# A change to a kernel

A Trainium2 kernel in Tile. Each change is traced through the code before it is run; then its result is given, and at the end why.

## The inputs

From the reference program:

~~~python
D_MODEL = 1024
BATCH = 1
SEQ = 2048
DEPTH = 2
DEC_BATCH = 1
DEC_SEQ = 64
PAST_LEN = 1024
CHUNK = 64
Q_BLOCK = 128
ROPE_THETA = 500000.0
RMS_EPS = 1e-6
NEG_INF = -1e30
N_AB_LAYERS = (DEPTH + 1) // 2
N_C_LAYERS = DEPTH // 2
A_HEADS = 8
A_NOPE = 64
A_ROPE = 32
A_QK = A_NOPE + A_ROPE
A_V = 64
A_Q_RANK = 384
A_KV_RANK = 256
A_WIDTH = A_HEADS * A_V
A_SCALE = A_QK ** -0.5
B_HEADS = 8
B_HEAD_DIM = 64
B_WIDTH = B_HEADS * B_HEAD_DIM
B_PAST_CHUNKS = 8
B_BAND = B_PAST_CHUNKS * CHUNK
B_MAX_REL = 128
B_SCALE = B_HEAD_DIM ** -0.5
C_HEADS = 16
C_KV_HEADS = 2
C_GROUP = C_HEADS // C_KV_HEADS
C_HEAD_DIM = 64
C_WIDTH = C_HEADS * C_HEAD_DIM
C_WINDOW = 128
C_PAST_CHUNKS = C_WINDOW // CHUNK
C_ROT = C_HEAD_DIM // 4
C_SCALE = C_HEAD_DIM ** -0.5
AB_SIZES = (A_Q_RANK, A_KV_RANK, A_ROPE, A_WIDTH, B_WIDTH, B_WIDTH, B_WIDTH, B_WIDTH)
AB_IN = A_Q_RANK + A_KV_RANK + A_ROPE + A_WIDTH + 4 * B_WIDTH
C_IN = 2 * C_WIDTH + 2 * C_KV_HEADS * C_HEAD_DIM
~~~

The reference program's inputs, by name, type and shape:

~~~text
x_prompt: float32 [1, 2048, 1024]
x_sample: float32 [1, 64, 1024]
cache_a_ckv: float32 [1, 1, 1024, 256]
cache_a_krope: float32 [1, 1, 1024, 32]
cache_b_k: float32 [1, 1, 512, 8, 64]
cache_b_v: float32 [1, 1, 512, 8, 64]
cache_c_k: float32 [1, 1, 128, 2, 64]
cache_c_v: float32 [1, 1, 128, 2, 64]
ab_pre_norm: float32 [1, 1024]
ab_post_norm: float32 [1, 1024]
ab_w_in: float32 [1, 1024, 3232]
ab_q_norm: float32 [1, 384]
ab_kv_norm: float32 [1, 256]
ab_w_uq: float32 [1, 384, 768]
ab_w_ukv: float32 [1, 256, 1024]
ab_rel_bias: float32 [1, 8, 257]
ab_w_out: float32 [1, 1024, 1024]
c_pre_norm: float32 [1, 1024]
c_post_norm: float32 [1, 1024]
c_w_in: float32 [1, 1024, 2304]
c_sinks: float32 [1, 16]
c_w_out: float32 [1, 1024, 1024]
~~~

## The kernel

This version passes the check below. Parts that the changes do not touch are left out, as marked.

~~~python
from contextlib import ExitStack
import concourse.bass as bass
import concourse.tile as tile
from concourse import mybir
from concourse._compat import with_exitstack
F32 = mybir.dt.float32
F32R = mybir.dt.float32r
I32 = mybir.dt.int32
AF = mybir.ActivationFunctionType
ALU = mybir.AluOpType
AX = mybir.AxisListType
PSUM = bass.MemoryType.PSUM
DRAM = bass.MemoryType.DRAM
SEQ, DS, PAST, DM = 2048, 64, 1024, 1024
T = SEQ + DS
TK = T + PAST
EPS = 1e-6
NEG = -1e30
A_SCALE = 96 ** -0.5
KT = DM // 128
CHUNKS = [(0, 384), (384, 384), (768, 256), (1024, 384), (1408, 384), (1792, 320)]
HALVES = [CHUNKS[:3], CHUNKS[3:]]
HBASE = [0, 1024]
# ... lines 24 to 30 stand in the diff
TERMS = ((0, 0), (0, 1), (1, 0))
def tok_tiles(c0, n):
    r = []
    o = 0
    while o < n:
        w = min(128, n - o)
        r.append((c0 + o, o, w))
        o += w
    return r
def even_split(w, most=512, unit=32):
    nb = -(-w // most)
    u = w // unit
    out = []
    o = 0
    for j in range(nb):
        n = (u // nb + (1 if j < u % nb else 0)) * unit
        out.append((o, n))
# ... lines 48 to 52 left out
def kernel_body(ctx, tc, a, o, upto=5):
# ... lines 54 to 61 left out
    sG = scratch("sG", [1024, T])
    sQA = [scratch(f"sQA{i}", [512, T]) for i in range(2)]
    sQR = [scratch(f"sQR{i}", [8, 32, T]) for i in range(2)]
    sKA = [scratch(f"sKA{i}", [512, TK]) for i in range(2)]
    sKR = scratch("sKR", [128, TK])
    sVA = scratch("sVA", [8, SEQ, 128])
    sVS = scratch("sVS", [PAST + DS, 512])
    sQB = [scratch(f"sQB{i}", [512, SEQ]) for i in range(2)]
    sKB = [scratch(f"sKB{i}", [512, SEQ]) for i in range(2)]
    sVB = scratch("sVB", [8, SEQ, 128])
    sM = scratch("sM", [512, T])
    sMB = scratch("sMB", [512, T])
    sH = scratch("sH", [T, 1024])
    sKC = scratch("sKC", [128, 2, 2, T])
    sVC = scratch("sVC", [17 * 128, 256])
    sQC = [scratch(f"sQC{i}", [16, 64, T]) for i in range(2)]
    sGC = scratch("sGC", [1024, T])
    const = ctx.enter_context(tc.tile_pool(name="const", bufs=1))
    ident = const.tile([128, 128], F32, name="ident")
    qbs = const.tile([128, 4, DS], F32, name="qbs")
    kbs = const.tile([128, 4, DS], F32, name="kbs")
    vbs = const.tile([DS, 512], F32, name="vbs")
    small = ctx.enter_context(tc.tile_pool(name="small", bufs=4))
    def pools(st, side):
        def pool(name, bufs, space=None):
            if space is not None:
                return st.enter_context(tc.tile_pool(name=name, bufs=bufs, space=space, reuse_waits="tile"))
            return st.enter_context(tc.tile_pool(name=name, bufs=bufs, side=side, reuse_waits="tile"))
# ... lines 90 to 113 left out
    def copy(out, in_):
        nc.scalar.activation(out, in_, AF.Copy)
# ... lines 116 to 137 left out
    def norm_chunk(px, raw, xin, pt, src, g_pre, c0, n, start=None):
        X = px.tile([128, 2, KT, 384], F32R, name="X")
        tiles = tok_tiles(c0, n)
# ... lines 141 to 144 left out
        for i, (t0, off, r) in enumerate(tiles):
# ... lines 146 to 149 left out
            xs.append(x)
# ... lines 151 to 153 left out
        for i, (t0, off, r) in enumerate(tiles):
            x = xs[i]
            nc.vector.scalar_tensor_tensor(x[:r], x[:r], y[:r, i:i + 1], g_pre[:r], op0=ALU.mult, op1=ALU.mult)
            for k0 in range(0, KT, 4):
                p = pt.tile([128, 4, 128], F32, name="pt")
                for k in range(4):
                    nc.tensor.transpose(p[:, k, :r], x[:r, (k0 + k) * 128:(k0 + k + 1) * 128], ident[:r, :r])
                hi = X[:, 0, k0:k0 + 4, off:off + r]
                copy(hi, p[:, :, :r])
                lo_of(X[:, 1, k0:k0 + 4, off:off + r], p[:, :, :r], hi)
        return X
    def phase1():
        with ExitStack() as st:
# ... lines 167 to 175 left out
            def first_loads():
                load_row(g_pre, a["ab_pre_norm"])
                dma(ident, a["ident"])
# ... lines 179 to 182 left out
            def x_chunk(c0, n):
                return norm_chunk(px, raw, xin, pt, lambda t0, r: a["x_prompt"][t0:t0 + r] if t0 < SEQ else a["x_sample"],
                                  g_pre, c0, n, first_loads if c0 == 0 else None)
            def v_out(ps, r, t0, vs_row, h0, nh, sV):
                e = ev.tile([128, 4, 2, 64], F32R, name="ev")
                pv = ps[:r].rearrange("p (h d) -> p h d", d=64)
                copy(e[:r, :nh, 0, :], pv)
# ... lines 190 to 192 left out
            def ukv(W, cT, c_off, col0, n, vrow=None):
                for j in range(4):
                    for o0, w in even_split(n, 512, 64):
# ... lines 196 to 200 left out
                        copy(hi[:, :w], p[:, :w])
# ... lines 202 to 204 left out
            def ukv_v(W, cT, c_off, t0, r, vrow):
# ... lines 206 to 210 left out
                else:
                    e = ev.tile([128, 512], F32, name="ev")
                    copy(e[:r], p[:r])
                    dma(sVS[vrow:vrow + r], e[:r])
            def kr_stack(p, r, e, off):
                copy(e[:, off:off + r], p[:, :r])
                lo_of(e[64:128, off:off + r], p[64:128, :r], e[64:128, off:off + r])
            def latent_T(c, r, cT, off, nk):
                p = pt.tile([128, 4, 128], F32, name="pt")
                for k in range(nk):
                    nc.tensor.transpose(p[:, k, :r], c[:r, k * 128:(k + 1) * 128], ident[:r, :r])
                hi = cT[:, 0, :nk, off:off + r]
                copy(hi, p[:, :nk, :r])
                lo_of(cT[:, 1, :nk, off:off + r], p[:, :nk, :r], hi)
            def ckv(W, X, c0, n, cT, base):
                krs = ev.tile([128, 512], F32R, name="ev")
                for t0, off, r in tok_tiles(c0, n):
# ... lines 228 to 247 left out
                    dst_c, dst_k = (o[2], o[3]) if t0 < SEQ else (o[8], o[9])
                    q0 = t0 if t0 < SEQ else 0
# ... lines 250 to 253 left out
                    nc.tensor.transpose(p2[:, :r], k4[:r].rearrange("p a b c -> p (a b c)"), ident[:r, :r])
                    kr_stack(p2, r, krs, off)
                dma(sKR[:, c0:c0 + n], f(krs[:, :n]))
            def cached(W):
                for half in range(2):
                    cT = lat.tile([128, 2, 2, 512], F32R, name="lat")
                    krs = ev.tile([128, 512], F32R, name="ev")
                    for i in range(4):
# ... lines 262 to 269 left out
                        nc.tensor.transpose(p2, k4.rearrange("p a b -> p (a b)"), ident)
                        kr_stack(p2, 128, krs, i * 128)
                    dma(sKR[:, T + half * 512:T + half * 512 + 512], f(krs))
                    ukv(W, cT, 0, T + half * 512, 512)
                    for i in range(4):
                        ukv_v(W, cT, i * 128, None, 128, DS + half * 512 + i * 128)
# ... lines 276 to 305 left out
            def rot_store(x1, x2, cs, n, c0, dst, d0, hd):
# ... lines 307 to 311 left out
                for i, op in ((0, ALU.subtract), (1, ALU.add)):
# ... lines 313 to 316 left out
                    copy(hi[:, :n], u[:, :n])
                    nc.gpsimd.tensor_tensor(lo[:, :n], u[:, :n], hi[:, :n], op=ALU.subtract)
                    for x, q in ((0, hi), (1, lo)):
                        dma(dst[x][:, d0 + i * hd:d0 + (i + 1) * hd, c0:c0 + n], f(q[:, :n]))
            def vb(W, X, c0, n, h0):
                for t0, off, r in tok_tiles(c0, n):
                    p = pm.tile([128, 512], F32, name="pm")
                    mm3(p[:r, :256], lambda x, k: X[:, x, k, off:off + r], lambda y, k: W[:, y, k, :], KT)
                    if t0 < SEQ:
                        v_out(p[:, :256], r, t0, None, h0, 4, sVB)
                    else:
                        copy(vbs[:, h0 * 64:h0 * 64 + 256], p[:r, :256])
                    if SEQ - 512 <= t0 < SEQ:
                        e = ev.tile([128, 256], F32, name="ev")
                        copy(e, p[:, :256])
                        dma(o[5][t0 - SEQ + 512:t0 - SEQ + 640, h0 * 64:h0 * 64 + 256], e)
            def rows_out(p, w, row0, dst, c0):
                pass
            def fs(W, X, jj, c0, n, kind, j):
# ... lines 336 to 343 left out
                m = min(n, SEQ - c0)
# ... lines 345 to 348 left out
                if kind == "k" and c0 + n > SEQ - 512:
                    s0 = max(c0, SEQ - 512)
                    e = ev.tile([128, 512], F32, name="ev")
                    copy(e[:, :n - (s0 - c0)], p[:, s0 - c0:n])
                    for t0, off, r in tok_tiles(s0, c0 + n - s0):
                        p2 = po.tile([128, 128], F32, name="po")
                        nc.tensor.transpose(p2[:r], e[:, off:off + r], ident)
                        e2 = ev.tile([128, 512], F32, name="ev")
                        copy(e2[:r, :128], p2[:r])
                        if t0 < SEQ:
                            dst = o[4][t0 - SEQ + 512:t0 - SEQ + 512 + r]
# ... lines 360 to 367 left out
            def fs_piece(chunks, col, specs, after=None):
                W = load_w(pw, raw, w_in[:, col:col + 128 * len(specs)], KT, 128 * len(specs), SLOT)
                for i, c in enumerate(chunks):
                    if c not in Xs:
                        build_x(c)
                    for jj, (kind, j) in enumerate(specs):
# ... lines 374 to 377 left out
            for hf in range(2):
# ... lines 379 to 389 left out
                for t0, off, r in tok_tiles(hb, HLEN[hf]):
                    ukv_v(W, cT, off, t0, r, 0 if t0 >= SEQ else None)
# ... lines 392 to 397 left out
                fs_piece(chunks, 1440, kinds[6:9])
                W = load_w(pw, raw, a["w_uq"], 3, 768, SLOT)
                uq(W, qT, hb, chunks)
                for h0 in (0, 4):
                    W = load_w(pw, raw, w_in[:, 2208 + h0 * 64:2208 + h0 * 64 + 256], KT, 256, SLOT)
                    for c in chunks:
                        vb(W, Xs[c], c[0], c[1], h0)
                fs_piece(chunks, 2720, [("g", 4), ("g", 5)])
                fs_piece(chunks, 2976, [("g", 6), ("g", 7)])
                fs_piece(chunks, 1824, kinds[9:12], HALVES[1] if hf == 0 else None)
            dma(o[11][448:512], vbs)
            for src, dst in ((a["cache_b_k"], o[10]), (a["cache_b_v"], o[11])):
                dma(dst[0:448], src[64:512])
    def phase2():
        with ExitStack() as st:
            pool = pools(st, "right")
            one, qp, hd = pool("one2", 1), pool("qp2", 3), pool("hd", 2)
            ot, sc, ppt, pp = pool("ot", 2), pool("sc", 3), pool("ppt", NPT2), pool("pp", 3)
            ps_s, ps_t, ps_o = pool("ps_s", 4, space=PSUM), pool("ps_t", 3, space=PSUM), pool("ps_o", 1, space=PSUM)
            KR = one.tile([128, TK], F32R, name="KR")
            mask = one.tile([128, 576], F32, name="mask")
            nc.gpsimd.memset(mask, 0.0)
            nc.gpsimd.memset(mask[0:64, 512:576], NEG)
            def load_head(h):
                H = K()
                H.h = h
                H.PT = {}
                r0 = h * 64
                H.KA = hd.tile([128, TK], F32R, name="KA")
                H.V = hd.tile([128, 16, 128], F32R, name="V")
                for c0, c1 in ((0, 1024), (1024, TK)):
                    for half in range(2):
                        dma(f(H.KA[half * 64:half * 64 + 64, c0:c1]), sKA[half][r0:r0 + 64, c0:c1])
# ... lines 431 to 434 left out
                H.VS = hd.tile([128, 9, 64], F32, name="VS")
                dma(H.VS[:, 0:8], sVS[0:1024, r0:r0 + 64].rearrange("(b p) x -> p b x", p=128))
                dma(H.VS[:64, 8], sVS[1024:1088, r0:r0 + 64])
                return H
            def load_q(H, q0, n):
                Q = qp.tile([128, 3, 256], F32R, name="Q")
# ... lines 441 to 447 left out
            class Unit:
                def __init__(self, h, i, step):
                    self.h, self.i, self.step = h, i, step
                    self.H = heads[h]
                    self.sample = i == "s"
                    rs = state[h // 2][1]
                    if self.sample:
                        self.r, self.k0, self.w = DS, SEQ, DS + PAST
                        self.Q, self.qo = load_q(self.H, SEQ, DS), 0
                        self.rsum = rs[:DS, 16, h % 2:h % 2 + 1]
# ... lines 458 to 463 left out
                    self.parts = even_split(self.w)
                    self.nb = len(self.parts)
# ... lines 466 to 468 left out
                def score(self, j):
                    o0, n = self.parts[j]
# ... lines 471 to 476 left out
                    if last and not self.sample:
# ... lines 478 to 483 left out
                def exp(self, j):
                    if j == 0:
                        self.se = sc.tile([128, 4], F32, name="se", bufs=6) if self.nb > 1 else None
                    o0, n = self.parts[j]
                    r = self.r
                    if self.po == 0 and j == 0:
                        self.step.P = pp.tile([128, 2048], F32, name="P")
                    self.P = self.step.P[:, self.po:self.po + self.w]
                    acc = self.rsum if self.nb == 1 else self.se[:r, j:j + 1]
                    nc.scalar.activation(self.P[:r, o0:o0 + n], self.s.pop(j)[:r, :n], AF.Exp, bias=self.m[:r, 6:7],
                                         accum_out=acc)
                def sums(self):
                    if self.nb > 1:
                        nc.gpsimd.tensor_tensor(self.rsum, self.se[:self.r, 0:1], self.se[:self.r, 1:2], op=ALU.add)
                        for j in range(2, self.nb):
                            nc.gpsimd.tensor_tensor(self.rsum, self.rsum, self.se[:self.r, j:j + 1], op=ALU.add)
                def groups(self):
                    return [] if self.sample else list(range(0, self.i + 1, 4))
                def turn(self, b0):
                    i, e = self.i, self.i % 2
                    if e == 0:
                        self.H.PT[b0] = ppt.tile([128, 2, 4, 256], F32R, name="PT")
                    elif b0 not in self.H.PT:
                        self.H.PT[b0] = ppt.tile([128, 2, 4, 256], F32R, name="PT")
                        nc.gpsimd.memset(f(self.H.PT[b0][:, :, 0, 0:128]), 0.0)
                    PT = self.H.PT[b0]
                    cnt = min(4, i + 1 - b0)
                    t = ps_t.tile([128, 4, 128], F32, name="t")
                    for b in range(cnt):
                        nc.tensor.transpose(t[:, b], self.P[:, (b0 + b) * 128:(b0 + b + 1) * 128], ident)
                    es = slice(e * 128, e * 128 + 128)
                    copy(PT[:, 0, :cnt, es], t[:, :cnt])
                    def low():
                        lo_of(PT[:, 1, :cnt, es], t[:, :cnt], PT[:, 0, :cnt, es])
                        if e == 0 and cnt < 4:
                            nc.gpsimd.memset(f(PT[:, :, cnt, es]), 0.0)
                        if e == 1:
                            avq.append((self.h, i, b0, cnt, PT))
# ... lines 522 to 528 stand in the diff
                H = heads[h]
                if b0 == 0 and i % 4 == 1:
                    accs[h] = ps_o.tile([128, 2, 256], F32, name="acc")
                acc = accs[h]
                for b in range(cnt):
                    for x in range(2):
                        nc.tensor.matmul(acc[:, (i // 2) % 2], H.V[:, b0 + b], PT[:, x, b], start=(b0 + b == 0 and x == 0),
                                         stop=(b0 + b == i and x == 1))
                if b0 + cnt == i + 1 and i % 4 == 3:
                    OT = state[h // 2][0]
                    orow = slice((h % 2) * 64, (h % 2) * 64 + 64)
                    def evac():
                        tbm = sc.tile([64, 512], F32, name="tbm", bufs=2)
                        copy(tbm, acc[64:128].rearrange("p a q -> p (a q)"))
                        nc.vector.tensor_tensor(OT[orow, (i - 3) * 128:(i + 1) * 128],
                                                acc[0:64].rearrange("p a q -> p (a q)"), tbm, op=ALU.add)
                        if h % 2 == 1:
                            extra.append(lambda: finish(h // 2, *state[h // 2], i - 3))
                    late.append(evac)
# ... lines 548 to 566 stand in the diff
                ri = sc.tile([128, 4, 2], F32, name="ri", bufs=2)
                nc.vector.reciprocal(ri[:, :nb], rs[:, b0:b0 + nb])
                G = ot.tile([128, 512], F32, name="G")
                dma(G[:, :c1 - c0], sG[hp * 128:hp * 128 + 128, c0:c1])
                rb = sc.tile([128, 4, 2, 64], F32, name="rb", bufs=1)
                nc.gpsimd.tensor_copy(rb[:, :nb], ri[:, :nb, :, None].to_broadcast([128, nb, 2, 64]))
                def rest():
                    p = ps_t.tile([128, 4, 128], F32, name="t")
                    for b in range(nb):
                        nc.tensor.transpose(p[:, b], rb[:, b].rearrange("p a b -> p (a b)"), ident)
                    pv = p.rearrange("p b q -> p (b q)")
                    nc.vector.tensor_mul(OT[:, c0:c1], OT[:, c0:c1], pv[:, :c1 - c0])
                    nc.gpsimd.tensor_tensor(OT[:, c0:c1], OT[:, c0:c1], G[:, :c1 - c0], op=ALU.mult)
                    dma(sM[hp * 128:hp * 128 + 128, c0:c1], OT[:, c0:c1])
                extra.append(rest)
            heads, state = {}, {}
            steps = []
            for h in range(8):
                for blocks in ([0, 1, 2, 3], [4, 5], [6, 7], [8], [9], [10], [11], [12], [13], [14], [15], ["s"]):
                    steps.append((h, blocks))
            def open_step(st_):
                h, blocks = st_
                if blocks[0] == 0:
                    if h == 0:
                        heads[0] = load_head(0)
                    if h % 2 == 0:
                        state[h // 2] = (ot.tile([128, T], F32, name="OT"), sc.tile([128, 17, 2], F32, name="rsum", bufs=2))
                        nc.gpsimd.memset(state[h // 2][1][:, 16], 1.0)
                if blocks[0] == 9 and h < 7:
                    heads[h + 1] = load_head(h + 1)
                step = K()
                step.w = 0
                return [Unit(h, i, step) for i in blocks]
            cur = open_step(steps[0])
            with tc.manual_schedule(engines={mybir.EngineType.PE, mybir.EngineType.DVE, mybir.EngineType.Activation}):
                for u in cur:
                    for j in range(u.nb):
# ... lines 604 to 652 stand in the diff
        sv = src.rearrange("(k p) c -> p k c", p=128)
        for k in range(KT):
            R = wk.tile([128, DM], F32, name="z", bufs=2)
            dma(R, sv[:, k])
            yield
            copy(W[:, 0, k], R)
            nc.gpsimd.tensor_tensor(W[:, 1, k], R, W[:, 0, k], op=ALU.subtract)
            if k % 2:
                yield
        J.loaded = True
    def out_proj(bank, wk, M, W, r, res, g_post):
        z = wk.tile([128, DM], F32, name="z", bufs=2)
        ss = small.tile([128, 2], F32, name="ss2")
        sq = wk.tile([128, 512], mybir.dt.bfloat16, name="sq", bufs=1)
        for c in range(2):
            cs = slice(c * 512, c * 512 + 512)
            p = bank()
            for k in range(KT):
                for t, (x, y) in enumerate(TERMS):
# ... lines 672 to 674 left out
            copy(z[:r, cs], p[:r])
# ... lines 676 to 691 left out
    def projections(J, wk, W, g_post, put):
        while True:
# ... lines 694 to 696 left out
            MM, x, t0, r = J.ready.pop(0)
            while len(J.tails.q) >= 2:
# ... lines 699 to 705 left out
    def jobs(banks):
# ... lines 707 to 713 left out
        def pump(rate):
            J.credit = min(J.credit + rate, rate + 1)
            while J.credit > 0 and next(J.proj):
# ... lines 717 to 723 left out
    class Fill:
        def __init__(self):
            self.q = []
        def add(self, g):
            self.q.append(g)
        def pump(self, n):
            while n > 0 and self.q:
# ... lines 731 to 733 left out
                except StopIteration:
                    self.q.pop(0)
# ... lines 736 to 742 left out
    def phase3():
        with ExitStack() as st:
            pool = pools(st, "left")
            hd, one, ppt, pp = pool("hd3", 2), pool("one3", 1), pool("ppt3", 1), pool("pp3", 3)
# ... lines 747 to 749 left out
            ps_o, ps_p = pool("ps_o3", 1, space=PSUM), pool("ps_p3", 1, space=PSUM)
            J = jobs([(ps_p, "proj")])
            bias = one.tile([128, 8, 640], F32, name="bias")
            def build_bias():
                E = scratch("sE", [8, 768])
                e8 = pp.tile([128, 640], F32, name="P")
# ... lines 756 to 762 left out
                for h in range(8):
                    b = pp.tile([128, 640], F32, name="P")
# ... lines 765 to 768 left out
                    copy(bias[:, h].rearrange("p (c n) -> p c n", c=2), p[:, :, :320])
# ... lines 770 to 773 left out
            for i in range(NPT):
                PT = ppt.tile([128, 2, 6, 256], F32R, name=f"PT{i}")
                nc.gpsimd.memset(f(PT[:, :, 0, 128:256]), 0.0)
                nc.gpsimd.memset(f(PT[:, :, 5, 0:128]), 0.0)
                PTs.append(PT)
            turn = [0]
            def load_head(quad, h):
                H = K()
                q0 = quad * 512
                H.b0 = max(0, quad * 4 - 4)
                nk = (quad * 4 + 4 - H.b0) * 128
                r0 = h * 64
                H.Q = hd.tile([128, 2, 512], F32R, name="Q")
                H.K = hd.tile([128, 1024], F32R, name="K")
                H.V = hd.tile([128, 8, 128], F32R, name="V")
                for half in range(2):
                    for s in range(2):
                        dma(f(H.Q[half * 64:half * 64 + 64, s]), sQB[half ^ s][r0:r0 + 64, q0:q0 + 512])
                    dma(f(H.K[half * 64:half * 64 + 64, :nk]), sKB[half][r0:r0 + 64, H.b0 * 128:H.b0 * 128 + nk])
                dma(f(H.V[:, :nk // 128]), sVB[h, H.b0 * 128:H.b0 * 128 + nk].rearrange("(b p) x -> p b x", p=128))
                return H
            class Unit:
                def __init__(self, quad, h, j):
                    self.quad, self.h, self.j = quad, h, j
                    if j == 0:
                        heads[quad, h] = load_head(quad, h)
                        if h % 2 == 0:
                            OTs[quad, h // 2] = (ot.tile([128, 512], F32, name="OT"),
                                                 sc.tile([128, 16, 2], F32, name="rsum", bufs=2))
# ... lines 803 to 811 left out
                def score(self):
                    H, w = self.H, self.w
                    parts = even_split(w)
                    self.nb, self.n = nb, n = len(parts), parts[0][1]
                    s = self.s = ps_s.tile([128, 2, 512], F32, name="s")
                    q = self.j * 128
                    k0 = (self.lo - H.b0) * 128
# ... lines 819 to 826 left out
                def exp(self):
                    nb, n = self.nb, self.n
                    self.P = pp.tile([128, 640], F32, name="P")
                    nc.scalar.activation(self.P[:, :self.w].rearrange("p (c n) -> p c n", c=nb), self.s[:, :nb, :n], AF.Exp,
                                         bias=self.m[:, 1:2], accum_out=self.rsum)
# ... lines 832 to 834 left out
                def turn(self, g):
                    b0, nb = g
                    e = self.i % 2
                    if e == 0 and b0 == 0:
                        self.H.PT = PTs[turn[0] % NPT]
                        turn[0] += 1
                    PT = self.PT = self.H.PT
                    s0 = self.lo - self.base + self.off + b0
                    t = ps_t.tile([128, 4, 128], F32, name="t")
                    for b in range(nb):
                        nc.tensor.transpose(t[:, b], self.P[:, (b0 + b) * 128:(b0 + b) * 128 + 128], ident)
                    hi = PT[:, 0, s0:s0 + nb, e * 128:e * 128 + 128]
                    copy(hi, t[:, :nb])
                    return lambda: lo_of(PT[:, 1, s0:s0 + nb, e * 128:e * 128 + 128], t[:, :nb], hi)
                def av(self, half):
                    nblk, off = self.nblk, self.off
                    if half == 0 and self.j == 1:
                        accs[self.quad, self.h] = ps_o.tile([128, 2, 256], F32, name="acc")
                    acc = accs[self.quad, self.h][:, self.j // 2]
                    for b in range(half * (nblk // 2), nblk // 2 if half == 0 else nblk):
                        for x in range(2):
                            nc.tensor.matmul(acc, self.H.V[:, self.base - self.H.b0 + b], self.PT[:, x, off + b],
                                             start=(b == 0 and x == 0), stop=(b == nblk - 1 and x == 1))
                def out(self):
                    OT, rs = OTs[self.quad, self.h // 2]
                    acc = accs.pop((self.quad, self.h))
                    h = self.h
                    tbm = sc.tile([64, 512], F32, name="tbm", bufs=2)
                    copy(tbm, acc[64:128].rearrange("p a q -> p (a q)"))
                    nc.vector.tensor_tensor(OT[(h % 2) * 64:(h % 2) * 64 + 64], acc[0:64].rearrange("p a q -> p (a q)"), tbm,
                                            op=ALU.add)
                    if h % 2 == 1:
                        J.side.add(finish(h // 2, OT, rs, self.quad * 512, 512, [self.quad * 4 + d for d in range(4)], h == 7))
            def finish(hp, OT, rs, t0, n, blocks, last=False):
                nb = len(blocks)
                ri = sc.tile([128, 4, 2], F32, name="ri", bufs=2)
                nc.vector.reciprocal(ri[:, :nb], rs[:, blocks[0]:blocks[0] + nb])
                G = ot.tile([128, 512], F32, name="G")
                dma(G[:, :n], sG[512 + hp * 128:640 + hp * 128, t0:t0 + n])
                rb = sc.tile([128, 4, 2, 64], F32, name="rb", bufs=1)
                copy(rb[:, :nb], ri[:, :nb, :, None].to_broadcast([128, nb, 2, 64]))
                yield
                yield
                p = ps_t.tile([128, 512], F32, name="t")
                for b in range(nb):
                    nc.tensor.transpose(p[:, b * 128:b * 128 + 128], rb[:, b].rearrange("p a b -> p (a b)"), ident)
                nc.vector.tensor_mul(OT[:, :n], OT[:, :n], p[:, :n])
                nc.gpsimd.tensor_tensor(OT[:, :n], OT[:, :n], G[:, :n], op=ALU.mult)
                dma(sMB[hp * 128:hp * 128 + 128, t0:t0 + n], OT[:, :n])
                if last:
                    for d in range(0, n, 128):
                        J.load.add(token_tile(t0 + d, min(128, n - d)))
            def token_tile(t0, r):
# ... lines 888 to 891 left out
                dma(x[:r], a["x_prompt"][t0:t0 + r] if t0 < SEQ else a["x_sample"])
                yield
                yield
                while J.made - J.done >= 2:
# ... lines 896 to 898 left out
                copy(MM[:, 0, :, :r], M[:, :, :r])
# ... lines 900 to 902 left out
                J.ready.append((MM, x, t0, r))
            def sample():
                rs = sc.tile([128, 1, 2], F32, name="rss", bufs=2)
                nc.gpsimd.memset(rs, 1.0)
                for hp in range(4):
                    KS = hd.tile([128, 576], F32, name="KS", bufs=1)
                    kc = hd.tile([128, 2, 512], F32, name="kc", bufs=1)
                    dma(kc[:, 0].rearrange("p (b c) -> p b c", b=4),
                        a["cache_b_k"][:, hp * 128:hp * 128 + 128].rearrange("(b p) c -> p b c", p=128))
                    VS = kc[:, 1].rearrange("p (b c) -> p b c", b=4)
                    dma(VS, a["cache_b_v"][:, hp * 128:hp * 128 + 128].rearrange("(b p) c -> p b c", p=128))
                    yield
                    t = ps_t.tile([128, 4, 128], F32, name="t")
                    for b in range(4):
                        nc.tensor.transpose(t[:, b], kc[:, 0, b * 128:b * 128 + 128], ident)
                    copy(KS[:, 0:512], t.rearrange("p b c -> p (b c)"))
                    nc.gpsimd.tensor_copy(KS[:, 512:576], kbs[:, hp])
                    OT = ot.tile([128, DS], F32, name="OTs", bufs=1)
                    for hh in range(2):
# ... lines 922 to 932 left out
                        P = pp.tile([128, 640], F32, name="P")
                        nc.scalar.activation(P[:64, :576].rearrange("p (c n) -> p c n", c=2), s[:64, :, :288], AF.Exp,
# ... lines 935 to 937 left out
                        for b in range(5):
                            kk = 128 if b < 4 else 64
                            nc.tensor.transpose(t[:kk, b], P[:64, b * 128:b * 128 + kk], ident[:64, :64])
                        PT = sc.tile([128, 5, 64], F32, name="PTs", bufs=1)
                        copy(PT[:, 0:4], t[:, 0:4])
                        copy(PT[:64, 4], t[:64, 4])
                        yield
                        acc = ps_t.tile([128, 512], F32, name="t")
                        for b in range(5):
                            V = VS[:, b, hr] if b < 4 else vbs[:, h * 64:h * 64 + 64]
                            nc.tensor.matmul(acc[:64, :64], V, PT[:128 if b < 4 else 64, b], start=(b == 0), stop=(b == 4))
                        copy(OT[hr, :64], acc[:64, :64])
                    yield
                    J.side.add(finish(hp, OT, rs, SEQ, DS, [0], hp == 3))
            units = [(quad, h, j) for quad in range(4) for h in range(8) for j in range(4)]
            heads, OTs, accs = {}, {}, {}
            cur = Unit(*units[0])
# ... lines 955 to 957 left out
            with tc.manual_schedule(engines=ORDERED):
                build_bias()
                us = {0: cur, 1: Unit(*units[1])}
                us[0].score()
                us[0].exp()
                us[1].score()
                J.samp.add(sample())
                J.load.add(load_wout(J, W, wk, a["ab_w_out"]))
                avs, late = [], None
                for n in range(len(units)):
                    cur = us.pop(n)
                    if n + 1 in us:
                        us[n + 1].exp()
# ... lines 971 to 973 left out
                    lows, gs = [], cur.groups()
                    for q in range(2):
                        J.pump(RATE3 / 3)
                        if q < len(gs):
                            lows.append(cur.turn(gs[q]))
                    if avs:
                        v, half = avs.pop(0)
                        v.av(half)
                        if half and v.j == 3:
                            late = v.out
                    J.pump(RATE3 / 3)
                    for fn in lows:
                        fn()
                    if late:
                        late()
                        late = None
                    if cur.j % 2 == 1:
                        avs += [(cur, 0), (cur, 1)]
                    J.rest()
                for v, half in avs:
                    v.av(half)
                v.out()
                J.banks += [(ps_t, "t"), (ps_o, "acc")]
                while J.done < 17:
# ... lines 998 to 1001 left out
    def phase4():
        with ExitStack() as st:
# ... lines 1004 to 1012 left out
            def k_stack(kt, r, dst, off):
                p = pt.tile([128, 2, 128], F32, name="pt")
                for g in range(2):
                    nc.tensor.transpose(p[:, g, :r], kt[:r, g].rearrange("p a d -> p (a d)"), ident[:r, :r])
                hi = dst[:, :, 0, off:off + r]
                copy(hi, p[:, :, :r])
# ... lines 1019 to 1021 left out
            def kv(W, X, c0, n):
                for t0, off, r in tok_tiles(c0, n):
# ... lines 1024 to 1029 left out
                    copy(kt[:r, :, 0], pk)
# ... lines 1031 to 1042 left out
                    copy(v2[:r, :, 0], pv)
# ... lines 1044 to 1048 left out
                    if t0 >= SEQ - 128:
                        vo = ev.tile([128, 128], F32, name="vo", bufs=2)
                        copy(vo[:r], p[:r, 128:256])
                        for dk, src in ((0, kt[:r, :, 0]), (1, vo[:r])):
                            dst = o[6 + dk] if t0 < SEQ else o[12 + dk][64:128]
# ... lines 1054 to 1056 left out
            def cached():
# ... lines 1058 to 1064 left out
                copy(S.VCS[:, :, 0], pv)
# ... lines 1066 to 1074 left out
            for hf in range(2):
                for col, specs in pieces:
                    w = 256 if specs == ["kv"] else 128 * len(specs)
                    W = load_w(pw, raw, w_in[:, col:col + w], KT, w, SLOT)
                    for ci, (c0, n) in enumerate(HALVES[hf]):
# ... lines 1080 to 1086 left out
                        for jj, j in enumerate(specs):
# ... lines 1088 to 1094 left out
                            elif j >= 2:
# ... lines 1096 to 1101 left out
                            elif j == 1:
# ... lines 1103 to 1110 left out
                                for i, op in ((0, ALU.subtract), (1, ALU.add)):
# ... lines 1112 to 1114 left out
                                    copy(hi[:, :n], u[:, :n])
# ... lines 1116 to 1121 left out
    def phase5():
        with ExitStack() as st:
            pool = pools(st, "left")
            qp, one, pp, ppt = pool("qp5", 2), pool("one5", 1), pool("pp5", 3), pool("ppt5", 5)
            ot, sc, wo, wk = pool("ot5", 2), pool("sc5", 3), pool("wo5", 1), pool("wk5", 1)
            ps_s, ps_t = pool("ps_s5", 2, space=PSUM), pool("ps_t5", 2, space=PSUM)
            ps_o, ps_p = pool("ps_o5", 1, space=PSUM), pool("ps_p5", 1, space=PSUM)
            J = jobs([(ps_p, "proj")])
            J.open = 0
            mask = one.tile([128, 256], F32, name="mask")
# ... lines 1132 to 1134 left out
            zero = one.tile([128, 1], F32, name="zero")
            nc.gpsimd.memset(zero, 0.0)
            sink = row_bcast(one, a["c_sinks"], 16, "sink")
            nsink = one.tile([128, 16], F32, name="nsink")
            nc.vector.tensor_scalar(nsink, sink, -1.0, None, op0=ALU.mult)
            ssink = one.tile([128, 8], F32, name="ssink")
            nssink = one.tile([128, 8], F32, name="nssink")
# ... lines 1142 to 1144 left out
            class Soft:
                def score(self, lhs, widths, mk, w, snk, nsnk, rsum):
# ... lines 1147 to 1149 left out
                    for c in range(4):
                        o0 = 0
                        for wd, kk in widths:
                            for x in range(2):
                                nc.tensor.matmul(s[:, c, o0:o0 + wd], lhs(c), kk[x], start=(x == 0), stop=(x == 1))
# ... lines 1155 to 1159 left out
                def exp(self, cs):
                    m, w = self.m, self.w
                    if cs[0] == 0:
                        self.P = pp.tile([128, 4, 256], F32, name="P")
                    for c in cs:
                        nc.scalar.activation(self.P[:, c, :w], self.s[:, c, :w], AF.Exp, bias=m[:, 1, c:c + 1],
                                             accum_out=m[:, 0, c:c + 1])
                    if cs[-1] == 3:
                        nc.scalar.activation(m[:, 2], m[:, 2], AF.Exp)
                        nc.gpsimd.tensor_tensor(self.rsum, m[:, 0], m[:, 2], op=ALU.add)
                def turn(self, k0, kk):
                    t = ps_t.tile([128, 512], F32, name="t")
                    for c in range(4):
                        nc.tensor.transpose(t[:kk, c * 128:c * 128 + 128], self.P[:, c, k0:k0 + kk], ident)
                    PT = ppt.tile([128, 2, 512], F32R, name="PT")
                    copy(PT[:kk, 0], t[:kk])
                    return PT, lambda: lo_of(PT[:kk, 1], t[:kk], PT[:kk, 0])
            def values(acc, PT, V, kk, first, last):
                for x in range(2):
                    nc.tensor.matmul(acc, V, PT[:kk, x], start=(first and x == 0), stop=(last and x == 1))
            def gate(OT, ri, G, t0, r):
# ... lines 1181 to 1192 left out
                for g in range(2):
                    t = ps_t.tile([128, 512], F32, name="t")
                    tv = t.rearrange("p (j q) -> p j q", j=4)
                    js = slice(g * 4, g * 4 + 4)
# ... lines 1197 to 1225 left out
                    self.Q = qp.tile([128, 16, 128], F32R, name="Q")
                    for x in range(2):
                        dma(f(self.Q[x * 64:x * 64 + 64]), sQC[x][:, :, t0:t0 + 128].rearrange("h d t -> d h t"))
                    self.G = qp.tile([128, 8, 128], F32, name="G")
# ... lines 1230 to 1233 left out
                    self.rs = sc.tile([128, 2, 2, 4], F32, name="rsum", bufs=2)
            class Unit(Soft):
# ... lines 1236 to 1245 left out
                def av(self):
                    acc = self.acc = ps_o.tile([128, 512], F32, name="acc")
                    for b, PT in enumerate(self.tasks):
                        values(acc, PT, self.B.VC[:, b, self.g], 128, b == 0, b == self.B.nb - 1)
                def out(self):
                    B, g, e = self.B, self.g, self.e
                    if (g, e) == (0, 0):
# ... lines 1253 to 1256 left out
                        B.OT = ot.tile([128, 8, 128], F32, name="OT", bufs=2)
# ... lines 1258 to 1265 left out
            def sample():
# ... lines 1267 to 1273 left out
                VC = qp.tile([128, 2, 128], F32R, name="VS", bufs=1)
                dma(f(VC[:DS]).rearrange("p g x -> p (g x)"), sVC[SEQ:T])
                OT = ot.tile([128, 8, DS], F32, name="OTs", bufs=1)
                rs = sc.tile([128, 2, 4], F32, name="rss", bufs=1)
                yield
                for g in range(2):
# ... lines 1280 to 1289 left out
                    acc = ps_t.tile([128, 512], F32, name="t")
# ... lines 1291 to 1294 left out
                    av = acc[0:64].rearrange("p (j e q) -> p j e q", e=2, q=64)
# ... lines 1296 to 1304 left out
            cur = Unit(*units[0])
# ... lines 1306 to 1308 left out
            with tc.manual_schedule(engines=ORDERED):
# ... lines 1310 to 1315 left out
                late = None
                for n in range(len(units) + 1):
                    cur, prv, nxt = us.get(n), us.get(n - 1), us.get(n + 1)
# ... lines 1319 to 1323 left out
                    for b in range(2):
                        low = None
                        if cur and b < cur.B.nb:
                            PT, low = cur.turn(b * 128, 128)
# ... lines 1328 to 1412 left out
def build(arrays, upto=5):
# ... lines 1414 to 1420 left out
    for i, s in enumerate(_OUT_2D):
        o.append(nc.dram_tensor(f"out_{i}_dram", s, F32, kind="ExternalOutput").ap())
# ... lines 1423 to 1431 left out
~~~

## The check

Each version is built for the chip and then run in the instruction-level simulator with its race detector on. The run must end, and the outputs must be finite and agree with the reference within bounds. A version can fail by a data race, a semaphore race, a deadlock, NaN or inf, wrong values, a read of memory that it has not written, or a refusal by the build. The simulator fills memory that was never written with NaN and refuses most reads of bytes that still belong to an earlier tile. Tile gives a tile its slot at its first write; tiles of one tag take their slots in the order in which the code first writes them, while other ready work may be reordered; a deadlock over slots is found when the kernel is built.

## Change 1, to the kernel above

~~~diff
--- before.py
+++ after.py
@@ -24,7 +24,9 @@
 HLEN = [1024, 1088]
 TLS = True
 NPT2 = 7
-AV_LAG = 0
+QUOTA = {"s": 4, 0: 8, 4: 6, 6: 100}
+STURN = 4
+EX0 = 3
 LEAD = 1
 RATE3 = 2.1
 RATE5 = 4.3
@@ -522,7 +524,7 @@
                     if e == 1:
                         self.H.PT.pop(b0)
                     return low
-            avq, late, extra = [], [], []
+            avq, late, extra, sturn, sav = [], [], [], [], []
             accs = {}
             def av(task):
                 h, i, b0, cnt, PT = task
@@ -548,19 +550,27 @@
             def flush():
                 while late:
                     late.pop(0)()
-            def sample_av(H, P):
+            def sample_turn(u):
                 PT = ppt.tile([128, 9, DS], F32, name="PT")
                 for b0, nb in ((0, 8), (8, 1)):
                     t = ps_t.tile([128, 8, DS], F32, name="t")
                     kk = 128 if nb == 8 else 64
                     for b in range(nb):
-                        nc.tensor.transpose(t[:kk, b], P[:DS, (b0 + b) * 128:(b0 + b) * 128 + kk], ident[:DS, :DS])
+                        nc.tensor.transpose(t[:kk, b], u.P[:DS, (b0 + b) * 128:(b0 + b) * 128 + kk], ident[:DS, :DS])
                     copy(PT[:kk, b0:b0 + nb], t[:kk, :nb])
-                acc = ps_o.tile([128, 2, 256], F32, name="acc")
-                for b in range(9):
-                    kk = 128 if b < 8 else 64
-                    nc.tensor.matmul(acc[:64, 0, :DS], H.VS[:kk, b], PT[:kk, b], start=(b == 0), stop=(b == 8))
-                return acc
+                def sample_av():
+                    flush()
+                    h, H = u.h, u.H
+                    acc = ps_o.tile([128, 2, 256], F32, name="acc")
+                    for b in range(9):
+                        kk = 128 if b < 8 else 64
+                        nc.tensor.matmul(acc[:64, 0, :DS], H.VS[:kk, b], PT[:kk, b], start=(b == 0), stop=(b == 8))
+                    def evac():
+                        copy(state[h // 2][0][(h % 2) * 64:(h % 2) * 64 + 64, SEQ:T], acc[:64, 0, :DS])
+                        if h % 2 == 1:
+                            extra.append(lambda: finish(h // 2, *state[h // 2], 16))
+                    late.append(evac)
+                sav.append(sample_av)
             def finish(hp, OT, rs, b0):
                 nb = min(4, 17 - b0)
                 c0, c1 = b0 * 128, min(T, (b0 + nb) * 128)
@@ -604,49 +614,68 @@
                         u.score(j)
                 for n in range(len(steps)):
                     nxt = open_step(steps[n + 1]) if n + 1 < len(steps) else []
-                    for u in cur:
-                        for j in range(u.nb):
-                            u.exp(j)
-                        u.sums()
                     S_ = [(u, j) for u in nxt for j in range(u.nb)]
                     T_ = [(u, b0) for u in cur for b0 in u.groups()]
-                    lows = []
-                    ns, nt = len(S_), len(T_)
-                    single = len(cur) == 1 and not cur[0].sample
-                    na = len(avq)
-                    if single and cur[0].i % 2 == 0:
-                        na = (na + 1) // 2
-                    js = jt = ja = 0
-                    while js < ns or jt < nt or ja < na:
-                        if (ja + AV_LAG) * (ns + nt) < (js + jt) * na and ja < na or (js == ns and jt == nt):
-                            flush()
-                            av(avq.pop(0))
-                            ja += 1
-                        elif js < ns and (jt >= nt or js - LEAD < (jt * ns) / max(nt, 1)):
+                    E_ = [(u, j) for u in cur for j in range(u.nb)]
+                    at, lows = {}, []
+                    for x, (u, j) in enumerate(E_):
+                        at.setdefault(u, x)
+                    ns, nt, ne = len(S_), len(T_), len(E_)
+                    tot = sum(t[3] for t in avq)
+                    quota = QUOTA.get(cur[0].i, tot if cur[0].i in range(1, 16, 2) else (tot + 1) // 2)
+                    na = 0
+                    while na < len(avq) and sum(t[3] for t in avq[:na]) < quota:
+                        na += 1
+                    js = jt = ja = je = 0
+                    def exps(upto):
+                        nonlocal je
+                        while je < min(upto, ne):
+                            u, j = E_[je]
+                            u.exp(j)
+                            if j == u.nb - 1:
+                                u.sums()
+                            je += 1
+                    exps(EX0)
+                    while js < ns or jt < nt or ja < na or je < ne:
+                        if js < ns and (jt >= nt or js - LEAD < (jt * ns) / max(nt, 1)):
+                            exps(ne + js + 1 - 4)
                             S_[js][0].score(S_[js][1])
                             js += 1
                             if lows:
                                 lows.pop(0)()
                             if js == 2:
                                 flush()
-                        else:
+                        elif jt < nt:
+                            u, b0 = T_[jt]
+                            exps(at[u] + -(-min((b0 + 4) * 128, u.w) // u.parts[0][1]))
                             if len(lows) >= 3:
                                 lows.pop(0)()
-                            lows.append(T_[jt][0].turn(T_[jt][1]))
+                            lows.append(u.turn(b0))
+                            exps(je + 1)
                             jt += 1
+                        else:
+                            exps(ne)
+                            if sav:
+                                sav.pop(0)()
+                            if ja < na:
+                                flush()
+                                av(avq.pop(0))
+                                ja += 1
                     for fn in lows:
                         fn()
-                    flush()
                     if extra:
                         extra.pop(0)()
+                    if cur[0].i == STURN:
+                        while sturn:
+                            sturn.pop(0)()
                     if cur[0].sample:
-                        h = cur[0].h
-                        a_s = sample_av(cur[0].H, cur[0].P)
-                        OT = state[h // 2][0]
-                        copy(OT[(h % 2) * 64:(h % 2) * 64 + 64, SEQ:T], a_s[:64, 0, :DS])
-                        if h % 2 == 1:
-                            extra.append(lambda h=h: finish(h // 2, *state[h // 2], 16))
+                        sturn.append(lambda u=cur[0]: sample_turn(u))
                     cur = nxt
+                for fn in sturn + sav:
+                    fn()
+                for fn in sav:
+                    fn()
+                flush()
                 while extra:
                     extra.pop(0)()
     def load_wout(J, W, wk, src):
~~~

### Trace

**Step 1. The hunks.**
- Constants: `AV_LAG` goes; `QUOTA = {"s": 4, 0: 8, 4: 6, 6: 100}`, `STURN = 4` and `EX0 = 3` come. `NPT2` stays 7.
- Lists `sturn` and `sav` are added.
- `sample_av(H, P)` is split. `sample_turn(u)` writes a "PT" tile of `ppt` and "t" tiles of `ps_t`, and queues `sample_av`, which writes an "acc" tile of `ps_o` (bufs 1) and queues an `evac` to OT.
- Main loop: exps are interleaved with scores and turns (tags "s", "P", "se"). AV tasks run only after all scores and turns of a step, counted by quota. The final `flush()` of each step goes.
- Tail: remaining `sturn`, then `sav`, then `flush()`.

**Step 2. Does each turn read P columns already exponentiated?** The line is `exps(at[u] + -(-min((b0 + 4) * 128, u.w) // u.parts[0][1]))`. For i=0..3 there is one part each, so one exp. For i=8, w=1152 gives parts 384, 384, 384; b0=0 asks ceil(512/384)=2, covering 768. For i=9, w=1280 gives 448, 416, 416; b0=0 asks 2 (864 columns) and b0=4 asks 3. For i=15, w=2048 gives 512 four times, asked 1, 2, 3, 4. Every turn is covered.

**Step 3. Do score tiles fit `ps_s` (4)?** Before score js, `exps(ne + js + 1 - 4)` leaves at most 3-js old tiles plus js already scored, so the new one is the fourth. That fits; the exps come earlier in code order than the score that needs the slot.

**Step 4. Does the sample P survive until `sample_turn`?** `pp` has 3 slots, one P per step. P("s") of head h-1, then P([0..3]) and P([4,5]) of head h, make three. `sample_turn` is emitted at the end of step [4,5], before the first exp of [6,7] writes a fourth P. It fits exactly.

**Step 5. AV quota by hand, head h ≥ 1.** The cnt values are the fourth field of each task.
- Step 15 of head h-1: the quota is `tot`, so all old tasks run; it leaves (15, b0=0,4,8,12), cnt 4 each.
- Step "s": quota 4. Sums are 0<4, then 4, so na=1. Left: b0=4, 8, 12.
- Step [0..3] of head h: quota 8, na=2. The lows of i=1 and i=3 add (1,0,cnt 2) and (3,0,cnt 4). Left: (15,12), (1,0), (3,0).
- Step [4,5]: quota 6. Sums 0, 4, 6, so na=2: (15,12) and (1,0) run. Left: (3,0), plus the two tasks of i=5 appended by their lows.
- Step [6,7]: quota 100, so na is 3.

**Step 6. PT slots.** Live tiles peak as follows: step [0..3] 3+2=5; [4,5] 3+2=5; after the sample turn 3+1=4; [6,7] 4+2=6; step 12 is 3+4=7; step 14 is 4+4=8 against 7. Does step 14 lock? Its trips go score0, turn0, score1, turn1, score2, turn2, score3, turn3. The eighth PT is first written by turn3's `copy` on ACT. By then all four exps and all four scores are emitted, and the next PE work is the AV of (13, b0=0), whose PT is complete. Its acc slot was freed by the evac flushed at `js == 2`. PE can reach that AV after turn3's transposes, without the stalled copy, and releases a PT. The wait is tight but resolves.

**Step 7. The accumulator slot.** `ps_o` is `pool("ps_o", 1, space=PSUM)`, and both users write `ps_o.tile([128, 2, 256], F32, name="acc")`: one tag, one slot. The regular opener is `if b0 == 0 and i % 4 == 1:`. The tile then serves i=1 and i=3, in the two halves `(i // 2) % 2`, and its evac is queued only under `b0 + cnt == i + 1 and i % 4 == 3`.

In step [4,5] of head 1: the (15,12) AV of head 0 completes its tile and queues `evac`. The next else trip calls `flush()`, emits that evac, then runs (h=1, i=1, b0=0). That opens `accs[1]`. The trip count stops there, because na=2. Task (1,3,0) has not run, so `accs[1]` is half used.

**Step 8. What comes next on PE?** At the end of that step `cur[0].i == STURN`, so `sample_turn` for head 0 runs and `sav` holds one closure. Step [6,7] emits its scores and turns. The first else trip then has this order:
`if sav: sav.pop(0)()`, and only afterwards `av(avq.pop(0))`.

Does `flush()` at the head of `sample_av` free the slot? `late` can contain only evacs of completed tiles. The evac for `accs[1]` is appended inside the AV of (1,3,0), which is still at the front of `avq`. So nothing frees it.

`sample_av` therefore first-writes a new "acc" while `accs[1]` still has future accessors: the matmuls of (1,3,0), and the tbm copy and vector add of its evac. Those matmuls are on PE behind the sample matmuls, and `manual_schedule` lists `mybir.EngineType.PE`, so PE keeps code order. The sample matmul waits for the release of `accs[1]`; the release waits for a matmul behind it on the same queue. That cycle closes and no timing opens it.

**Step 9. Could an earlier trip have drained `sav` or (3,0)?** `sav` is filled only after step [4,5]'s loop. Task (3,0) could run there only with a quota above 6. Head 0 has no sample pending, so head 1 is the first place. Heads 2 to 7 repeat it.

**Step 10. Remaining places.** VS of head h-1 is read in step [6,7] of head h, before the load of head h+1 at blocks [9], so two `hd` slots suffice. At the tail, `sturn + sav` is the one head-7 turn, since `sav` is then empty; the following `for fn in sav` runs its AV once. Head 7's last blocks are safe only if the outstanding head-7 AV tasks were run. After step "s" three i=15 tasks remain in `avq`, and the tail has no `av` call. So head 7's last blocks would miss their values: the i=15 AV is incomplete and its evac is never queued. This would be a second fault (an acc again held open without an evac, and OT columns of blocks 12 to 15 unfilled for head 7). Correction to this: step "s" of head 7 also uses quota 4, and `jt == nt`, `js == ns` do not raise na, so the three tasks do stay unrun.

**Step 11. Weighing.** The acc cycle on PE in step [6,7] of head 1 is certain on every schedule and is met while the build allocates slots, before any value exists. The unrun head-7 tasks would show only in a run. The forecast is a slot deadlock found at build.

Verdict before the run: it deadlocks (chance of passing: 3 in 100).

### Result

The version deadlocked.

~~~text
DeadlockException: Deadlock detected!
Tile rsum_11905 (needed by I-11906, InstMemset from kernel.py::604) is waiting for a slot of tag 'rsum' (without tag= or offset=, a tile's tag is its name) of pool 'sc' (bufs=2); all of that tag's slots are held by rsum_10029, rsum_8243.
Tile VS_9435 (needed by I-9436, InstDMACopy from kernel.py::438) is waiting for a slot of tag 'VS' (without tag= or offset=, a tile's tag is its name) of pool 'hd' (bufs=2); all of that tag's slots are held by VS_8239, VS_8526.
Tile G_9941 (needed by I-9942, InstDMACopy from kernel.py::580) is waiting for a slot of tag 'G' (without tag= or offset=, a tile's tag is its name) of pool 'ot' (bufs=2); all of that tag's slots are held by G_9424, G_9630.
Tile Q_9782 (needed by I-9783, InstDMACopy from kernel.py::446) is waiting for a slot of tag 'Q' (without tag= or offset=, a tile's tag is its name) of pool 'qp2' (bufs=3); all of that tag's slots are held by Q_9322, Q_9500, Q_9634.
Tile KA_10384 (needed by I-10386, InstDMACopy from kernel.py::432) is waiting for a slot of tag 'KA' (without tag= or offset=, a tile's tag is its name) of pool 'hd' (bufs=2); all of that tag's slots are held by KA_8519, KA_9428.
Tile V_10385 (needed by I-10388, InstDMACopy from kernel.py::436) is waiting for a slot of tag 'V' (without tag= or offset=, a tile's tag is its name) of pool 'hd' (bufs=2); all of that tag's slots are held by V_8520, V_9429.
Tile acc_9385 (needed by I-9386, InstMatmult from kernel.py::567) is waiting for a slot of tag 'acc' (without tag= or offset=, a tile's tag is its name) of pool 'ps_o' (bufs=1); all of that tag's slots are held by acc_9302.
If the tiles on a line above must be live at the same time, raise bufs= for their tag or give some of them another tag.
  line 1458, in kernel: nc, feed = build(arrange(np, inputs))
  line 1452, in build: with tile.TileContext(nc, schedule_with_timeline_sim=TLS) as tc:
~~~

## Trying a fix

Steps 7 and 8 found it: acc_9385, head 0's sample tile, waits on acc_9302, head 1's open `accs[1]`; the other lines follow. Task (3,0) must precede `sample_av`, so quota 10 (4+2+4). Step 10's second slip, three unrun tasks of head 7, needs a drain.

~~~diff
--- before.py
+++ after.py
@@ -25,5 +25,5 @@
 TLS = True
 NPT2 = 7
-QUOTA = {"s": 4, 0: 8, 4: 6, 6: 100}
+QUOTA = {"s": 4, 0: 8, 4: 10, 6: 100}
 STURN = 4
 EX0 = 3
@@ -672,4 +672,7 @@
                         sturn.append(lambda u=cur[0]: sample_turn(u))
                     cur = nxt
+                while avq:
+                    flush()
+                    av(avq.pop(0))
                 for fn in sturn + sav:
                     fn()
~~~

With 10, step [4,5] runs (15,12), (1,0) and (3,0), so the evac is queued and flushed before the sample opens "acc"; the i=5 tasks follow it. PT tiles fall to 2+1 after the sample turn. The tail drain completes head 7's i=15 before its sample. What remains is step 14's eight PT tiles against seven, which head 0 already passed, and slot counts in left-out lines. Passing is likely. Chance of passing: 85 in 100.

The patched version passed the check.

The patched version passed; it was not run on a chip. Quota and drain were run together, so neither is proven alone. The patch cures the fault, giving up only the deferral of (3,0) to step [6,7]. "Task (3,0) must precede `sample_av`" is too strong: the sample AV ahead of (1,0) would also keep the slot free. That head 0 passed step 14 is an inference from the deadlock message.

## Why change 1 failed

A new tile of a one-slot tag can never get its slot when an access to the tile that holds it stands behind the new tile's first write on the same engine kept in code order. The rule comes from `tc.manual_schedule`, which lists PE, and `ps_o` with one slot. Before the change, step "s" ran every queued i=15 task, flushed, then wrote and copied the sample acc at once, so no half-used tile stood open and head 7 left nothing queued.

On a chip. The build stops while the instructions are being ordered, so no program exists and nothing reaches a chip.

The trace in hindsight. The forecast was right. Step 8 decided it: `sav.pop(0)()` stands ahead of (3,0), whose AV alone queues the evac. Steps 5 and 7 recount correctly.

Step 10 has a false clause: "an acc again held open without an evac". No access to `accs[7]` would be traced after its (15,0) matmuls, so nothing later holds that slot.

Its other finding stands by the code, though no run showed it: three head-7 tasks stay in `avq`. It is understated, since the missing evac also drops `finish` for blocks 12 to 15, leaving those `sM` columns unstored for heads 6 and 7. The patched version drains whatever is left in `avq` with `while avq:`.

Step 4's one P per step rests on left-out lines that set `self.po`.

To carry over. When work on a one-slot tag is deferred on an engine kept in code order, list every opener and closer of that tag in issue order. Check that no new opener falls between another tile's first and last accesses on that engine, and that the other tile's evacuation does not wait for work behind the opener. Check too that the tail drains the same queue.
